# A change to a kernel

A Trainium2 kernel in Tile. Each change is traced through the code before it is run; then its result is given, and at the end why.

## The inputs

From the reference program:

~~~python
D_MODEL = 1024
BATCH = 1
SEQ = 2048
DEPTH = 1
DEC_BATCH = 8
DEC_SEQ = 16
PAST_LEN = 512
CHUNK = 64
SGU_CHUNK = 128
SB_BLOCK = 128
MIX_WIDTH = D_MODEL
SGU_WIDTH = MIX_WIDTH // 2
SGU_HEADS = 4
SGU_HEAD_DIM = SGU_WIDTH // SGU_HEADS
SB_WIDTH = MIX_WIDTH - SGU_WIDTH
SB_HEADS = 8
SB_HEAD_DIM = SB_WIDTH // SB_HEADS
D_FF = ((8 * D_MODEL // 3 + 127) // 128) * 128
CONV_WIDTH = 3
IN_WIDTH = 2 * SGU_WIDTH + 3 * SB_WIDTH
EPS = 1e-6
kernel_name = "hybrid_sgu_stickbreak_convffn_step"
_drawn_inputs = setup_inputs
def setup_inputs(seed: int = 0) -> dict:
    key = jax.random.key(seed)
    ks = jax.random.split(key, 24)
    n = lambda i, shape, s=1.0: jax.random.normal(ks[i], shape, jnp.float32) * s
    gain = lambda i, width: 1.0 + n(i, (DEPTH, width), 0.1)
    return {
        "x_prompt": n(0, (BATCH, SEQ, D_MODEL)),
        "x_sample": n(1, (DEC_BATCH, DEC_SEQ, D_MODEL)),
        "cache_sb_k": n(2, (DEPTH, DEC_BATCH, PAST_LEN, SB_HEADS, SB_HEAD_DIM)),
        "cache_sb_v": n(3, (DEPTH, DEC_BATCH, PAST_LEN, SB_HEADS, SB_HEAD_DIM)),
        "cache_ffn_conv": n(4, (DEPTH, DEC_BATCH, CONV_WIDTH - 1, 2 * D_FF)),
        "w_in": n(5, (DEPTH, D_MODEL, IN_WIDTH), D_MODEL ** -0.5),
        "g_pre_mix": gain(6, D_MODEL),
        "ln_v_g": gain(7, SGU_WIDTH),
        "ln_v_b": n(8, (DEPTH, SGU_WIDTH), 0.01),
        "w_spatial": n(9, (DEPTH, SGU_HEADS, SGU_CHUNK, SGU_CHUNK), SGU_CHUNK ** -0.5),
        "b_spatial": 1.0 + n(10, (DEPTH, SGU_HEADS, SGU_CHUNK), 0.1),
        "g_out_a": gain(11, SGU_WIDTH),
        "g_out_b": gain(12, SB_WIDTH),
        "w_out": n(13, (DEPTH, MIX_WIDTH, D_MODEL), MIX_WIDTH ** -0.5),
        "g_post_mix": gain(14, D_MODEL),
        "g_pre_ffn": gain(15, D_MODEL),
        "w_up": n(16, (DEPTH, D_MODEL, 2 * D_FF), D_MODEL ** -0.5),
        "conv_w": n(17, (DEPTH, CONV_WIDTH, 2 * D_FF), CONV_WIDTH ** -0.5),
        "conv_b": n(18, (DEPTH, 2 * D_FF), 0.01),
        "w_down": n(19, (DEPTH, D_FF, D_MODEL), D_FF ** -0.5),
        "g_post_ffn": gain(20, D_MODEL),
    }
def setup_inputs(seed=0):
    import zlib
    import numpy as np
    out = dict(_drawn_inputs(seed))
    spreads = {}
    factors = {'ln_v_b': 5.926, 'conv_b': 6.788}
    for name, (base, spread) in spreads.items():
        noise = np.random.default_rng([zlib.crc32(name.encode()), seed]).standard_normal(out[name].shape)
        drawn = base * np.exp(spread * noise) if base else spread * noise
        out[name] = __import__('jax').numpy.asarray(drawn.astype(out[name].dtype))
    for name, factor in factors.items():
        out[name] = (out[name] * factor).astype(out[name].dtype)
    return out
~~~

## The kernel

This version passes the check below. Parts that the changes do not touch are left out, as marked.

~~~python
from contextlib import ExitStack
import concourse.bass as bass
import concourse.tile as tile
from concourse import mybir
from concourse._compat import with_exitstack
F32 = mybir.dt.float32
F32R = mybir.dt.float32r
AF = mybir.ActivationFunctionType
ALU = mybir.AluOpType
PSUM = bass.MemoryType.PSUM
DRAM = bass.MemoryType.DRAM
P = 128
D = 1024
KD = D // P
SEQ = 2048
NSAMP = 128
NB, NS = 8, 16
TOK = SEQ + NSAMP
NTT = TOK // P
SGW = 512
HEADS, HD = 8, 64
PAST = 512
DFF = 2816
NF = DFF // P
# ... lines 25 to 31 stand in the diff
C_GPM, C_GOM, C_GPF, C_GOF = 0, 8, 16, 24
C_GA, C_GB = 32, 36
C_CW = 40
C_CB = C_CW + 3 * 2 * NF
C_N = C_CB + 2 * NF
@with_exitstack
def hybrid_kernel(ctx: ExitStack, tc: tile.TileContext, a: dict):
    nc = tc.nc
    dma = nc.sync.dma_start
    loaded = []
    def load(out, in_):
        with ExitStack() as c:
            if loaded:
                c.enter_context(tc.issue_after(loaded[-1]))
            loaded.append(dma(out, in_).ins)
    cpool = ctx.enter_context(tc.tile_pool(name="const", bufs=1, reuse_waits="tile"))
    dpool = ctx.enter_context(tc.tile_pool(name="dram", bufs=1, space=DRAM))
    ident = cpool.tile([P, P], F32, name="ident")
    ones = cpool.tile([P, P], F32, name="ones")
    mhalf = cpool.tile([P, 8], F32, name="mhalf")
    cvec = cpool.tile([P, C_N], F32, name="cvec")
# ... lines 53 to 56 left out
    nc.vector.tensor_copy(onesr, ones)
    masks = cpool.tile([P, NS], F32, name="masks")
    warm = cpool.tile([P, 1], F32, name="warm")
# ... lines 60 to 65 stand in the diff
            for i, (c0, c1) in enumerate(zip(cuts, cuts[1:])):
                sh = list(shape)
                sh[axis] = c1 - c0
                self.t.append(dpool.tile(sh, dt, name=f"{name}{i}").bitcast(F32))
        def parts(self, c0, c1):
            out = []
            for t, b0, b1 in zip(self.t, self.cuts, self.cuts[1:]):
                lo, hi = max(b0, c0), min(b1, c1)
                if lo < hi:
                    ix = [slice(None)] * self.axis + [slice(lo - b0, hi - b0)]
                    out.append((t[tuple(ix)], lo - c0, hi - c0))
            return out
    LATE = [0, PIECES[-1][0], TOK]
# ... lines 79 to 85 stand in the diff
    chains = []
    def tick():
        for g in list(chains):
            if next(g, StopIteration) is StopIteration:
                chains.remove(g)
    def finish():
        while chains:
            tick()
    def store(out, in_, then=None, wait=1):
        def chain():
            for _ in range(wait):
                yield
            stores.append(dma(out, in_).ins)
            if then is not None:
                stored.add(then)
        chains.append(chain())
    stored, stores = set(), []
    def drive(jobs, ready=(), more=()):
        more, nxt = list(more), []
# ... lines 105 to 116 left out
    def split(pool, src, shape, tag, bufs=None):
        hi = pool.tile(shape, F32R, tag=tag + "hi", name=tag + "hi", bufs=bufs)
        lo = pool.tile(shape, F32R, tag=tag + "lo", name=tag + "lo", bufs=bufs)
# ... lines 120 to 122 left out
    def weights(src, keep=None, out=None):
        wpool = wpools[-1]
        n = src.shape[1]
        wr = wpool.tile([P, KD, P], F32, tag="wr", name="wr", bufs=2)[:, :n]
# ... lines 127 to 129 left out
        hi, lo = out
# ... lines 131 to 143 left out
    def rstd_chain(pool, pspool, key, acc, n, width, shared=None, w=None):
# ... lines 145 to 148 left out
        out = pspool.tile([P, 512], F32, tag="st" + key, name="rb", bufs=1)
# ... lines 150 to 163 left out
        parts = 2 if w else 1
# ... lines 165 to 182 left out
        acc = pool.tile([P, 182], F32, tag="sqa" + key, name="sqa", bufs=1)
        for k0 in range(0, nk, 4):
# ... lines 185 to 187 left out
        return (yield from rstd_chain(pool, pspool, key, acc, n, width, w=182))[1]
    def sq_step(pool, key, acc, src, first, n, eng=None):
        if first:
            nc.scalar.activation(acc[:, :n], src, AF.Square)
        else:
            sq = pool.tile([P, TAIL if key == "y" else 384], F32, tag="sq1" + key, name="sq1", bufs=2)
            nc.scalar.activation(sq[:, :n], src, AF.Square)
            (eng or nc.gpsimd).tensor_tensor(out=acc[:, :n], in0=acc[:, :n], in1=sq[:, :n], op=ALU.add)
    held = set()
    def lock(key):
        while key in held:
            yield
        held.add(key)
    def mm3(ps, whi, wlo, ahi, alo, start, stop):
        nc.tensor.matmul(ps, lhsT=whi, rhs=ahi, start=start, stop=False)
        nc.tensor.matmul(ps, lhsT=whi, rhs=alo, start=False, stop=False)
        nc.tensor.matmul(ps, lhsT=wlo, rhs=ahi, start=False, stop=stop)
    kqs = ExitStack()
    kq, first = [], {}
    def open_kq():
        kq.append(kqs.enter_context(tc.tile_pool(name="p2k", bufs=1, reuse_waits="tile", side="right")))
    def load_keys(t, h, part):
        src, o0, o1 = k_s[h // 2].parts(NSAMP, TOK)[part]
        for hl in range(2):
            load(t.bitcast(F32)[hl * 64:hl * 64 + 64, o0:o1], src[hl, (h % 2) * 64:(h % 2 + 1) * 64])
# ... lines 213 to 221 stand in the diff
                    src[:, (h % 2) * 64:(h % 2 + 1) * 64].rearrange("j p n -> p j n"))
        return t
    with ExitStack() as c1:
        one = c1.enter_context(tc.tile_pool(name="p1c", bufs=1, reuse_waits="tile"))
        two = c1.enter_context(tc.tile_pool(name="p1b", bufs=2, reuse_waits="tile"))
        gat = c1.enter_context(tc.tile_pool(name="p1g", bufs=2, reuse_waits="tile"))
        prep = ExitStack()
        pre = prep.enter_context(tc.tile_pool(name="p1x", bufs=3, reuse_waits="tile", side="right"))
        wpools.append(c1.enter_context(tc.tile_pool(name="w1", bufs=2, reuse_waits="tile")))
        late = c1.enter_context(tc.tile_pool(name="p1l", bufs=2, reuse_waits="tile"))
        ps1 = c1.enter_context(tc.tile_pool(name="p1ps", bufs=6, space=PSUM, reuse_waits="tile"))
        ps1s = c1.enter_context(tc.tile_pool(name="p1st", bufs=1, space=PSUM, reuse_waits="tile"))
        def prep_chain(pc, H):
# ... lines 235 to 239 left out
            for k0 in range(0, KD, 4):
# ... lines 241 to 250 left out
                        yield
                sq_sum(pre, "p", acc, x[:, :, :n], k0 == 0, n)
                yield
# ... lines 254 to 282 stand in the diff
                        yield
                    fn()
                if len(H) < 4:
                    chains.append(chain())
                else:
                    fn()
            def feature(fw, evac):
                def run(w):
                    whi, wlo = w
                    ps = ps1.tile([P, 512], F32, tag="ps", name="psf")[:, :n]
                    for k in range(KD):
                        mm3(ps, whi[:, k], wlo[:, k], H[0][:, k, :n], H[1][:, k, :n], k == 0, k == KD - 1)
                        if k == 3:
                            tick()
                    evac(ps)
                return (lambda: weights(a["win_f"][fw])), run
            def token(which, evac):
                pss = []
                def fetch(k):
                    wk = gat.tile([P, 512], F32, tag="wk", name="wk", bufs=3)
                    load(wk, a["win_t"][which, k])
                    return split(gat, wk, [P, 512], "wk", bufs=3)
                def run(k, w):
                    whi, wlo = w
                    if k == 0:
                        pss.extend(ps1.tile([P, 512], F32, tag="ps", name="pst") for _ in range(ntile))
                    for i in range(ntile):
                        hi, lo = H[0][:, k, i * P:(i + 1) * P], H[1][:, k, i * P:(i + 1) * P]
                        nc.tensor.matmul(pss[i], lhsT=hi, rhs=whi, start=(k == 0), stop=False)
                        nc.tensor.matmul(pss[i], lhsT=hi, rhs=wlo, start=False, stop=False)
                        nc.tensor.matmul(pss[i], lhsT=lo, rhs=whi, start=False, stop=(k == KD - 1))
                    if k == KD - 1:
# ... lines 315 to 330 stand in the diff
                    bst = two.tile([P, 6], F32, tag="bst", name="bst")
                    nc.vector.bn_stats(out=bst, in_=vt)
# ... lines 333 to 336 left out
                    rs = two.tile([P, 1], F32, tag="rs", name="rs")
                    nc.gpsimd.tensor_tensor(out=rs, in0=ve, in1=mhalf[:, 0:1], op=ALU.pow)
                    yield
                    nc.vector.tensor_scalar(out=vt, in0=vt, scalar1=bag[:, 0:1], scalar2=rs[:, 0:1],
                                            op0=ALU.subtract, op1=ALU.mult)
# ... lines 342 to 349 stand in the diff
                vt = gat.tile([P, 512], F32, tag="vt", name="vt")
# ... lines 351 to 388 stand in the diff
                thl = late.tile([P, 2, 384], F32R, tag="thl", name="thl", bufs=3)[:, :, :n]
                if isq:
# ... lines 391 to 397 left out
                store((q_s if isq else k_s)[f].parts(c0, c0 + n)[0][0].rearrange("h p n -> p h n"),
                      thl.bitcast(F32), (ft, pi))
                if c0 == 0:
# ... lines 401 to 412 stand in the diff
        for pi in range(len(PIECES)):
            Hn = [] if pi + 1 < len(PIECES) else None
            jobs += piece_jobs(pi, H, Hn)
            if Hn is not None:
                H = Hn
        def early():
            while len(H) < 4:
                yield
            prep.close()
            open_kq()
            for g in (1, 0):
                first["K", g] = key_tile(g)
# ... lines 425 to 432 stand in the diff
            yield
            yield
# ... lines 435 to 442 stand in the diff
            tick()
        dma(ident, a["ident"])
        chains.append(load_consts())
# ... lines 446 to 556 stand in the diff
                if ("K", g) not in shared:
# ... lines 558 to 626 stand in the diff
        s0, n0, n1 = FBLK[fb]
        subs = [(o, min(182, n0 + n1 - o)) for o in range(0, n0 + n1, 182)]
# ... lines 629 to 641 left out
        nxt = fetch_x1(*subs[0])
# ... lines 643 to 659 left out
    ypool = ctx.enter_context(tc.tile_pool(name="y", bufs=1, reuse_waits="tile", side="right"))
    h2 = []
    with ExitStack() as c3:
        ains = [c3.enter_context(tc.tile_pool(name=f"p3a{i}", bufs=1, reuse_waits="tile")) for i in range(2)]
        two = c3.enter_context(tc.tile_pool(name="p3b", bufs=2, reuse_waits="tile"))
        ps3 = c3.enter_context(tc.tile_pool(name="p3ps", bufs=5, space=PSUM, reuse_waits="tile"))
        ps3s = c3.enter_context(tc.tile_pool(name="p3st", bufs=1, space=PSUM, reuse_waits="tile"))
        def mix_prep_chain(pi, A):
# ... lines 668 to 672 left out
            ob = []
            for f0, f1, pool in ((0, 3, ains[0]), (3, 4, two)):
                t = pool.tile([P, f1 - f0, 384], F32, tag="obr", name="ob", bufs=1)
                ob += [t[:, f, :n] for f in range(f1 - f0)]
# ... lines 677 to 683 stand in the diff
                sq_step(two, "x", acc, ob[f], f == 0, n, nc.vector)
            yield
# ... lines 686 to 697 left out
            def fetch(k):
                t = two.tile([P, 2, 384], F32, tag="x", name="x", bufs=3)
                (load if k < 6 else dma)(t[:, :, :n], a["xT"][:, k:k + 2, c0:c0 + n])
                x.append(t)
# ... lines 702 to 749 left out
                    st["sum"] = two.tile([P, 384], F32, tag="sumx", name="sumx")
# ... lines 751 to 753 left out
                ps = ps3.tile([P, 512], F32, tag="ps", name="psm")
# ... lines 755 to 777 left out
        jobs = []
# ... lines 779 to 784 left out
    with ExitStack() as c4:
        two = c4.enter_context(tc.tile_pool(name="p4b", bufs=2, reuse_waits="tile"))
        one = c4.enter_context(tc.tile_pool(name="p4c", bufs=1, reuse_waits="tile"))
        psu = c4.enter_context(tc.tile_pool(name="p4u", bufs=2, space=PSUM, reuse_waits="tile"))
        psd = c4.enter_context(tc.tile_pool(name="p4d", bufs=2, space=PSUM, reuse_waits="tile"))
# ... lines 790 to 794 left out
        NT = 726
        def block_jobs(fb, h2, h2n):
# ... lines 797 to 804 left out
                ps = psu.tile([P, 1024], F32, tag="pu", name="pu")
# ... lines 806 to 845 left out
            def down(f0, G, m, parts, w):
                dhi, dlo = w
                if f0 == 0 and m == 0:
                    st["acc"] = one.tile([P, KD, NT], F32, tag="acc", name="acc")
                acc = st["acc"]
                last = f0 + G == NF
                CS = [slice(0, 362), slice(362, NT)]
                if last and h2n is None:
                    CS = [slice(0, TAIL), slice(TAIL, NT)]
# ... lines 855 to 871 left out
                            st["sum", pi] = one.tile([P, TAIL], F32, tag=f"sumy{pi}", name="sumy")
# ... lines 873 to 878 left out
                def fetch():
                    if pi == 0:
                        if m == 0:
                            st["keep"] = hpool.tile([P, KD, 728], F32R, tag="hlo", name="wl").rearrange(
                                "p k n -> p (k n)")
                        n = G * P
                        out = None
                        if (m + 1) * 2 * n <= KD * 728:
                            out = [st["keep"][:, (2 * m + i) * n:(2 * m + i + 1) * n].rearrange(
                                "p (i n) -> p i n", i=G) for i in range(2)]
                        st["w", m] = weights(a["wdown"][m][:, f0:f0 + G], out=out)
                    return st["w", m]
# ... lines 891 to 907 left out
            def y_chain(acc, c, pi, ssum):
# ... lines 909 to 915 left out
                for k in range(KD):
                    o = acc[:, k, c]
                    xr = two.tile([P, 364], F32, tag="xr", name="xr", bufs=4)
# ... lines 919 to 924 left out
                    for (lo, gc, ln) in parts:
                        (nc.gpsimd if k % 2 else nc.vector).tensor_tensor(
                            out=xr[:, lo:lo + ln], in0=xr[:, lo:lo + ln], in1=o[:, lo:lo + ln], op=ALU.add)
                        store(a["o_yT"][k, :, gc:gc + ln], xr[:, lo:lo + ln], wait=0)
# ... lines 929 to 963 left out
        jobs = []
# ... lines 965 to 972 left out
def _layout(inputs):
# ... lines 974 to 978 left out
    def tiles(w):
        k, m = w.shape
        return w.reshape(k // P, P, m // P, P).transpose(2, 1, 0, 3)
    o = {}
# ... lines 983 to 989 stand in the diff
    o["wdown"] = tiles(i["w_down"][0])
    o["cvec"] = np.concatenate(
        [cols(i[n][0]) for n in ("g_pre_mix", "g_post_mix", "g_pre_ffn", "g_post_ffn", "g_out_a", "g_out_b")]
# ... lines 993 to 999 stand in the diff
    o["hist"] = i["cache_ffn_conv"][0].transpose(2, 0, 1).reshape(2 * NF, P, NB, 2).transpose(1, 0, 2, 3)
    o["ident"] = np.eye(P, dtype=f32)
# ... lines 1002 to 1020 left out
    kk = r["o_kT"].T
    v = r["o_v"]
    c = np.ascontiguousarray
    cs = r["o_cs"].transpose(2, 3, 1, 0).reshape(1, NB, 2, 2 * DFF)
# ... lines 1025 to 1029 left out
~~~

## The check

Each version is built for the chip and then run in the instruction-level simulator with its race detector on. The run must end, and the outputs must be finite and agree with the reference within bounds. A version can fail by a data race, a semaphore race, a deadlock, NaN or inf, wrong values, a read of memory that it has not written, or a refusal by the build. The simulator fills memory that was never written with NaN and refuses most reads of bytes that still belong to an earlier tile. Tile gives a tile its slot at its first write; tiles of one tag take their slots in the order in which the code first writes them, while other ready work may be reordered; a deadlock over slots is found when the kernel is built.

## Change 1, to the kernel above

~~~diff
--- before.py
+++ after.py
@@ -25,7 +25,7 @@
 EPS = 1e-6
 PIECES = [(0, 384), (384, 384), (768, 384), (1152, 384), (1536, 384), (1920, 256)]
 FBLK = [(0, 362, 364), (722, 364, 364), (1448, 364, 364)]
-ORDER = [0, 8, 9, 1, 10, 2, 11, 3, 12, 4, 13, 5, 14, 6, 15, 7]
+PAIRS = [0, 4, 1, 5, 2, 6, 3, 7]
 FGROUPS = [5, 5, 4, 4, 4]
 NPART = 2
 TAIL = 470
@@ -60,6 +60,7 @@
     nc.scalar.activation(warm, mhalf[:, 0:1], AF.Gelu_apprx_tanh)
     qs = cpool.tile([P, 2, 4, NSAMP], F32R, name="qs")
     ks = cpool.tile([P, 2, 4, NSAMP], F32R, name="ks")
+    rall = cpool.tile([P, NTT], F32, name="rall")
     class Scratch:
         def __init__(self, name, shape, axis, cuts, dt=F32):
             self.axis, self.cuts, self.t = axis, cuts, []
@@ -79,7 +80,8 @@
     q_s = [Scratch(f"q_s{f}_", [2, P, TOK], 2, LATE, F32R) for f in range(4)]
     k_s = [Scratch(f"k_s{f}_", [2, P, TOK], 2, LATE, F32R) for f in range(4)]
     v_s = Scratch("v_s", [TOK, 512], 0, LATE)
-    na_s = dpool.tile([2, 4, P, TOK], F32R, name="na_s")
+    va_s = Scratch("va_s", [TOK, 512], 0, LATE)
+    na_s = Scratch("na_s", [2, 4, P, TOK], 3, [p[0] for p in PIECES] + [TOK], F32R)
     ob_s = Scratch("ob_s", [4, P, TOK], 2, [0, NSAMP] + [NSAMP + c * 512 for c in range(1, 5)])
     x1_s = Scratch("x1_s", [KD, P, TOK], 2, [0, 768, 1536, TOK])
     wpools = []
@@ -213,9 +215,9 @@
     def key_tile(h):
         slot = 2 if h == HEADS - 1 else h % 3
         return kq[slot // 2].tile([P, SEQ], F32R, tag=f"K{slot}", name="K2", bufs=1)
-    def load_queries(h, c):
-        t = kq[0].tile([P, 2, 512], F32R, tag="Q", name="Q", bufs=4)
-        for src, o0, o1 in q_s[h // 2].parts(NSAMP + c * 512, NSAMP + (c + 1) * 512):
+    def load_queries(h, pr):
+        t = kq[0].tile([P, 2, 256], F32R, tag="Q", name="Q", bufs=5)
+        for src, o0, o1 in q_s[h // 2].parts(NSAMP + pr * 256, NSAMP + (pr + 1) * 256):
             for hl in range(2):
                 rows = slice(hl * 64, hl * 64 + 64)
                 load(t.bitcast(F32)[rows, :, o0:o1],
@@ -254,29 +256,18 @@
             r, rp = yield from rstd_chain(late, ps1s, "p", acc, n, D, w=384)
             rb = late.tile([P, 384], F32, tag="rb", name="rb")
             nc.vector.tensor_copy(rb[:, :n], rp[:, :n])
+            nc.vector.tensor_copy(rall[:, c0 // P:(c0 + n) // P], r[:, :n // P])
             H += [r, rb]
         lng = one.tile([P, 2, 512], F32, name="lng")
-        bsp = one.tile([P, 2, 4, P], F32, name="bsp")
-        wst = one.tile([P, 2, 4, P], F32, name="wst")
         def load_consts():
             yield
             dma(lng, a["ln"])
-            dma(bsp, a["bsp"])
-            nc.gpsimd.memset(wst, 0.0)
-            dma(wst[:, 1], a["wst"])
-            for b in range(NB):
-                dma(wst[b * NS:(b + 1) * NS, 0, :, b * NS:(b + 1) * NS], a["wst"][0:NS, :, 0:NS])
-            for i in range(2):
-                nc.gpsimd.affine_select(out=wst[:, i], in_=wst[:, i], pattern=[[0, 4], [1, P]],
-                                        compare_op=ALU.is_ge, fill=0.0, base=0, channel_multiplier=-1)
             yield
             dma(masks, a["masks"])
         def piece_jobs(pi, H, Hn):
             c0, n = PIECES[pi]
             ntile = n // P
             jobs = []
-            us_ = []
-            va = []
             def when_ready(fn):
                 def chain():
                     while len(H) < 4:
@@ -315,16 +306,10 @@
                         for i in range(ntile):
                             evac(i, pss[i])
                 return [(lambda k=k: fetch(k), lambda w, k=k: run(k, w)) for k in range(KD)]
-            def evac_u(f, ps):
-                if f == 0:
-                    us_.append(gat.tile([P, 4, 384], F32, tag="u", name="u"))
-                u = us_[0]
-                nc.vector.tensor_tensor(out=u[:, f, :n], in0=ps, in1=H[3][:, :n], op=ALU.mult)
-                nc.scalar.activation(u[:, f, :n], u[:, f, :n], AF.Gelu_apprx_tanh)
             def evac_va(i, ps):
                 vt = gat.tile([P, 512], F32, tag="va", name="va", bufs=4)
                 nc.scalar.activation(vt, ps, AF.Gelu_apprx_tanh, scale=H[2][:, i:i + 1])
-                va.append(vt)
+                r0 = c0 + i * P
                 def chain():
                     for _ in range(i):
                         yield
@@ -342,8 +327,9 @@
                     nc.vector.tensor_tensor(out=vt, in0=vt, in1=lng[:, 0], op=ALU.mult)
                     yield
                     nc.vector.tensor_tensor(out=vt, in0=vt, in1=lng[:, 1], op=ALU.add)
-                    if c0 + i * P == 0:
+                    if r0 == 0:
                         dma(a["o_sgv"], vt)
+                    store(va_s.parts(r0, r0 + P)[0][0], vt)
                 chains.append(chain())
             def evac_v(i, ps):
                 r0 = c0 + i * P
@@ -351,38 +337,6 @@
                 nc.scalar.activation(vt, ps, AF.Copy, scale=H[2][:, i:i + 1])
                 store(a["o_v"][r0:r0 + P], vt)
                 store(v_s.parts(r0, r0 + P)[0][0], vt)
-                if i == ntile - 1:
-                    chains.append(gate_chain())
-            def gate_chain():
-                u = us_[0]
-                for i in range(ntile):
-                    ps = ps1.tile([P, 4, P], F32, tag="ps", name="psg")
-                    kind = 0 if c0 + i * P == 0 else 1
-                    for h in range(4):
-                        nc.tensor.matmul(ps[:, h], lhsT=va[i][:, h * P:(h + 1) * P], rhs=wst[:, kind, h],
-                                         start=True, stop=True)
-                    mx = two.tile([P, 4, P], F32, tag="mx", name="mx", bufs=1)
-                    nc.vector.tensor_tensor(out=mx, in0=ps, in1=bsp[:, kind], op=ALU.add)
-                    us = u[:, :, i * P:(i + 1) * P]
-                    nc.vector.tensor_tensor(out=us, in0=us, in1=mx, op=ALU.mult)
-                yield
-                acc = two.tile([P, 384], F32, tag="sumg", name="sumg", bufs=1)
-                for f in range(4):
-                    sq_step(two, "g", acc, u[:, f, :n], f == 0, n, nc.vector)
-                yield
-                yield
-                ra = (yield from rstd_chain(two, ps1s, "g", acc, n, SGW, w=384))[1]
-                for f in range(4):
-                    nhl = late.tile([P, 2, 384], F32R, tag="thl", name="nhl", bufs=3)[:, :, :n]
-                    nc.vector.scalar_tensor_tensor(out=u[:, f, :n], in0=u[:, f, :n],
-                                                   scalar=cvec[:, C_GA + f:C_GA + f + 1], in1=ra[:, :n],
-                                                   op0=ALU.mult, op1=ALU.mult)
-                    nc.scalar.copy(nhl[:, 0], u[:, f, :n])
-                    nc.vector.tensor_tensor(out=nhl[:, 1], in0=u[:, f, :n], in1=nhl[:, 0].bitcast(F32),
-                                            op=ALU.subtract)
-                    store(na_s.bitcast(F32)[:, f, :, c0:c0 + n].rearrange("h p n -> p h n"), nhl.bitcast(F32))
-                    if f == 1:
-                        yield
             def evac_qk(ft, ps):
                 isq, f = ft < 4, ft % 4
                 tf = late.tile([P, 384], F32, tag="tf", name="tf")
@@ -401,12 +355,10 @@
                     nc.vector.tensor_copy((qs if isq else ks)[:, :, f], thl[:, :, :NSAMP].bitcast(F32))
                 if ft == 4 and Hn is not None:
                     chains.append(prep_chain(PIECES[pi + 1], Hn))
-            for f in range(4):
-                jobs.append(feature(f, lambda ps, f=f: when_ready(lambda: evac_u(f, ps))))
-            jobs += token(1, evac_va)
-            jobs += token(0, evac_v)
+            jobs += token(1, lambda i, ps: when_ready(lambda: evac_va(i, ps)))
+            jobs += token(0, lambda i, ps: when_ready(lambda: evac_v(i, ps)))
             for ft in (4, 5, 6, 7, 0, 1, 2, 3):
-                jobs.append(feature(4 + ft, lambda ps, ft=ft: evac_qk(ft, ps)))
+                jobs.append(feature(ft, lambda ps, ft=ft: evac_qk(ft, ps)))
             return jobs
         jobs = []
         H = H0 = []
@@ -425,8 +377,8 @@
             for g in range(2):
                 load_keys(first["K", g], g, 0)
                 yield
-                for c in (2, 0):
-                    first["Q", g, c] = load_queries(g, c)
+                for pr in (PAIRS[1], PAIRS[0]):
+                    first["Q", g, pr] = load_queries(g, pr)
                     yield
             while (4, len(PIECES) - 1) not in stored:
                 yield
@@ -435,8 +387,8 @@
             for g in range(2):
                 load_keys(first["K", g], g, 1)
                 yield
-        head = jobs[-24]
-        jobs[-24] = (head[0], lambda w: (chains.append(early()), head[1](w)))
+        head = jobs[-20]
+        jobs[-20] = (head[0], lambda w: (chains.append(early()), head[1](w)))
         ready = [jobs[0][0]()]
         chains.append(prep_chain(PIECES[0], H0))
         for _ in range(4):
@@ -446,111 +398,127 @@
         drive(jobs, ready)
         finish()
     with ExitStack() as c2:
-        sam = c2.enter_context(tc.tile_pool(name="p2s", bufs=1, reuse_waits="tile"))
+        fil = c2.enter_context(tc.tile_pool(name="p2f", bufs=1, reuse_waits="tile"))
         c2.push(kqs)
         two = c2.enter_context(tc.tile_pool(name="p2b", bufs=2, reuse_waits="tile"))
         kq.append(two)
-        psz = c2.enter_context(tc.tile_pool(name="p2z", bufs=4, space=PSUM, reuse_waits="tile"))
-        pst = c2.enter_context(tc.tile_pool(name="p2t", bufs=3, space=PSUM, reuse_waits="tile"))
+        psz = c2.enter_context(tc.tile_pool(name="p2z", bufs=3, space=PSUM, reuse_waits="tile"))
+        pst = c2.enter_context(tc.tile_pool(name="p2t", bufs=2, space=PSUM, reuse_waits="tile"))
         pso = c2.enter_context(tc.tile_pool(name="p2o", bufs=1, space=PSUM, reuse_waits="tile"))
-        def weigh(W, step, fill, hide):
-            big = W > 1024
-            s = two.tile([P, 2048 if big else 1024], F32, tag="sB" if big else "sS", name="s", bufs=3)
-            S = two.tile([P, 2056 if big else 1032], F32, tag="SB" if big else "SS", name="S")
+        psf = c2.enter_context(tc.tile_pool(name="p2g", bufs=2, space=PSUM, reuse_waits="tile"))
+        def weigh(W, step, fill, hide, carry):
+            s = two.tile([P, 1024], F32, tag="s", name="s", bufs=4)
+            S = two.tile([P, 1032], F32, tag="S", name="S", bufs=3)
             for c0 in range(0, W, step):
                 cn = min(step, W - c0)
                 z = psz.tile([P, 512], F32, tag="z", name="z")[:, :cn]
                 fill(z, c0, cn)
                 nc.scalar.activation(s[:, c0:c0 + cn], z, AF.Sigmoid)
-                if c0 + cn == W:
+                if hide and c0 + cn == W:
                     hide(s)
                 nc.gpsimd.tensor_scalar(out=S[:, c0:c0 + cn], in0=s[:, c0:c0 + cn], scalar1=-1.0, scalar2=1.0,
                                         op0=ALU.mult, op1=ALU.add)
-            nc.gpsimd.memset(S[:, W:W + 1], 1.0)
+            if carry is None:
+                nc.gpsimd.memset(S[:, W:W + 1], 1.0)
+            else:
+                nc.gpsimd.tensor_copy(S[:, W:W + 1], carry)
             R = S[:, 0:W][:, ::-1]
-            nc.vector.tensor_tensor_scan(out=R, data0=R, data1=R, initial=1.0, op0=ALU.mult, op1=ALU.bypass)
+            nc.vector.tensor_tensor_scan(out=R, data0=R, data1=R, initial=1.0 if carry is None else carry,
+                                         op0=ALU.mult, op1=ALU.bypass)
             nc.vector.tensor_tensor(out=s[:, :W], in0=s[:, :W], in1=S[:, 1:W + 1], op=ALU.mult)
-            return s
-        def transposed(w, W, wT):
-            nb = (W + P - 1) // P
-            for j0 in range(0, nb, 4):
-                jn = min(4, nb - j0)
-                pt = pst.tile([P, 4, P], F32, tag="pt", name="pt")
-                full = 0
-                for j in range(jn):
-                    kn = min(P, W - (j0 + j) * P)
-                    nc.tensor.transpose(pt[:kn, j], w[:, (j0 + j) * P:(j0 + j) * P + kn], ident)
-                    if kn == P:
-                        full += 1
-                    else:
-                        nc.scalar.copy(wT[:kn, j0 + j], pt[:kn, j])
-                if full:
-                    nc.scalar.copy(wT[:, j0:j0 + full], pt[:, :full])
+            return s, S
         loaded.append(stores[-1])
         units = []
-        obs = sam.tile([P, 4, NSAMP], F32, name="obs")
-        sam.tile([P, 176], F32, name="pad")
+        obs = fil.tile([P, 4, NSAMP], F32, name="obs")
         def sample_unit(b):
             W = PAST + NS
+            H = W // 2
             st = {}
             def pre():
-                qb = sam.tile([P, 2, 640], F32R, tag="qb", name="qb")
-                nc.gpsimd.memset(qb.bitcast(F32), 0.0)
+                qb = [fil.tile([P, KD * P], F32R, tag=t, name="qb", bufs=2)[:, :640] for t in ("xh", "xl")]
                 for hl in range(2):
+                    nc.gpsimd.memset(qb[hl].bitcast(F32), 0.0)
                     for g in range(2):
                         rows = slice(g * 64, g * 64 + 64)
                         nc.vector.tensor_copy(
-                            qb[rows, hl].rearrange("p (k c) -> p k c", c=160)[:, :, g * NS:(g + 1) * NS],
+                            qb[hl][rows].rearrange("p (k c) -> p k c", c=160)[:, :, g * NS:(g + 1) * NS],
                             qs[rows, hl, :, b * NS:(b + 1) * NS].bitcast(F32))
-                vnew = sam.tile([NS, 512], F32, tag="vnew", name="vnew")
+                vnew = fil.tile([P, 512], F32, tag="va", name="vnew", bufs=2)[:NS]
                 load(vnew, v_s.parts(b * NS, (b + 1) * NS)[0][0])
-                khi = sam.tile([P, 4, W], F32R, tag="ckhi", name="ckhi")
-                klo = sam.tile([P, 4, W], F32R, tag="cklo", name="cklo")
-                kr = sam.tile([P, 4, 512], F32, tag="vc", name="kr")[:, :, :PAST]
-                load(kr, a["ckT"][b])
-                tc.keep_in_program_order(nc.scalar.copy(khi[:, :, :PAST], kr))
-                tc.keep_in_program_order(nc.vector.tensor_tensor(
-                    out=klo[:, :, :PAST], in0=kr, in1=khi[:, :, :PAST].bitcast(F32), op=ALU.subtract))
-                for hl, kk in enumerate((khi, klo)):
-                    nc.vector.tensor_copy(kk[:, :, PAST:], ks[:, hl, :, b * NS:(b + 1) * NS].bitcast(F32))
-                vc = sam.tile([P, 4, 512], F32, tag="vc", name="vc")
+                vc = fil.tile([P, 4, 512], F32, tag="ub", name="vc", bufs=2)
+                k = []
+                for c in range(2):
+                    k0, k1 = c * H, min((c + 1) * H, PAST)
+                    n = k1 - k0
+                    kr = fil.tile([P, 4 * H], F32, tag="xr", name="kr").rearrange("p (k n) -> p k n", k=4)[:, :, :n]
+                    load(kr, a["ckT"][b][:, :, k0:k1])
+                    hi, lo = (fil.tile([P, 4 * H], F32R, tag=f"fw{2 * c + i}", name=f"ck{i}").rearrange(
+                        "p (k n) -> p k n", k=4) for i in range(2))
+                    tc.keep_in_program_order(nc.scalar.copy(hi[:, :, :n], kr))
+                    tc.keep_in_program_order(nc.vector.tensor_tensor(
+                        out=lo[:, :, :n], in0=kr, in1=hi[:, :, :n].bitcast(F32), op=ALU.subtract))
+                    if n < H:
+                        for hl, kk in enumerate((hi, lo)):
+                            nc.vector.tensor_copy(kk[:, :, n:], ks[:, hl, :, b * NS:(b + 1) * NS].bitcast(F32))
+                    k.append((hi, lo))
                 load(vc, a["cv"][b])
-                st["k"], st["v"] = (qb, khi, klo), (vc, vnew)
+                st["k"], st["v"] = (qb, k), (vc, vnew)
             def weights_():
-                qb, khi, klo = st["k"]
+                qb, k = st["k"]
                 def fill(z, c0, cn):
+                    hi, lo = k[c0 // H]
                     for kt in range(4):
-                        q0, q1 = qb[:, 0, kt * P:(kt + 1) * P], qb[:, 1, kt * P:(kt + 1) * P]
-                        mm3(z, q0, q1, khi[:, kt, c0:c0 + cn], klo[:, kt, c0:c0 + cn], kt == 0, kt == 3)
+                        q0, q1 = (q[:, kt * P:(kt + 1) * P] for q in qb)
+                        mm3(z, q0, q1, hi[:, kt], lo[:, kt], kt == 0, kt == 3)
                 def hide(s):
                     nc.gpsimd.tensor_tensor(out=s[:, PAST:W], in0=s[:, PAST:W], in1=masks, op=ALU.mult)
-                st["w"] = weigh(W, W // 2, fill, hide)
+                st["w"] = weigh(W, H, fill, hide, None)[0]
             def transposes():
-                st["wT"] = sam.tile([P, 5, P], F32, tag="wTs", name="wT")
-                transposed(st["w"], W, st["wT"])
+                w = st["w"]
+                wT = st["wT"] = fil.tile([P, 8 * P], F32, tag="nhl", name="wTs").rearrange("p (j c) -> p j c", c=P)
+                pt = pst.tile([P, 4, P], F32, tag="pt", name="pt")
+                for j in range(4):
+                    nc.tensor.transpose(pt[:, j], w[:, j * P:(j + 1) * P], ident)
+                nc.scalar.copy(wT[:, :4], pt)
+                pt = pst.tile([P, 4, P], F32, tag="pt", name="pt")
+                nc.tensor.transpose(pt[:NS, 0], w[:, PAST:W], ident)
+                nc.scalar.copy(wT[:NS, 4], pt[:NS, 0])
             def values(part):
                 if part:
                     return
                 vc, vnew = st["v"]
-                po = pso.tile([P, 4, 64], F32, tag="po", name="po")
-                for kt in range(4):
-                    cs = slice(kt * P, (kt + 1) * P)
-                    for j in range(5):
-                        kn = P if j < 4 else NS
-                        nc.tensor.matmul(po[:, kt], lhsT=vc[:, j, cs] if j < 4 else vnew[:, cs],
-                                         rhs=st["wT"][:kn, j, (kt // 2) * 64:(kt // 2) * 64 + 64],
-                                         start=(j == 0), stop=(j == 4))
-                for kt in range(4):
-                    for g in range(2):
-                        o = (kt % 2) * 32 + g * NS
-                        nc.vector.tensor_copy(obs[g * 64:g * 64 + 64, kt, b * NS:(b + 1) * NS],
-                                              po[g * 64:g * 64 + 64, kt, o:o + NS])
+                wT = st["wT"]
+                po = pso.tile([P, 256], F32, tag="po", name="pos")[:, :P]
+                for j in range(5):
+                    kn = P if j < 4 else NS
+                    for kt in range(4):
+                        cs = slice(kt * P, (kt + 1) * P)
+                        nc.tensor.matmul(po[kt * 32:(kt + 1) * 32], lhsT=wT[:kn, j, kt * 32:(kt + 1) * 32],
+                                         rhs=vc[:, j, cs] if j < 4 else vnew[:, cs], start=(j == 0), stop=(j == 4))
+                o = fil.tile([P, 512], F32, tag="o", name="os", bufs=2)[:, :P]
+                nc.scalar.copy(o, po)
+                pt = pst.tile([P, 4, P], F32, tag="pt", name="pt")
+                nc.tensor.transpose(pt[:, 0], o, ident)
+                for g in range(2):
+                    rows = slice(g * 64, g * 64 + 64)
+                    nc.vector.tensor_copy(obs[rows, :, b * NS:(b + 1) * NS], pt[rows, 0].rearrange(
+                        "p (k c) -> p k c", c=32)[:, :, g * NS:(g + 1) * NS])
                 if b == NB - 1:
                     dma(ob_s.parts(0, NSAMP)[0][0].rearrange("f p n -> p f n"), obs)
             return pre, weights_, transposes, values
-        def prompt_unit(hp, t, g, shared):
-            W = P * (t + 1)
-            h, c = 2 * hp + g, t // 4
+        def sections(pr):
+            n = 2 * pr + 2
+            if n <= 8:
+                return [(0, n)]
+            left = 4 if n <= 12 else 8
+            return [(left, n), (0, left)]
+        def prompt_unit(hp, pr, sec, i, g, shared):
+            t = 2 * pr + i
+            b0, b1 = sections(pr)[sec]
+            n = min(b1, t + 1) - b0
+            own = b0 + n == t + 1
+            W = P * n
+            h, c = 2 * hp + g, pr // 2
             cs = slice(NSAMP + c * 512, NSAMP + (c + 1) * 512)
             st = {}
             def pre():
@@ -558,69 +526,186 @@
                     shared["K", g] = key_tile(h)
                     for part in range(2):
                         load_keys(shared["K", g], h, part)
-                if ("Q", g, c) not in shared:
-                    shared["Q", g, c] = load_queries(h, c)
+                if ("Q", g, pr) not in shared:
+                    shared["Q", g, pr] = load_queries(h, pr)
             def weights_():
-                if g == 0 and t == ORDER[2]:
+                if "V" not in shared and pr == PAIRS[1]:
                     shared["V"] = two.tile([P, 16, P], F32, tag="V", name="V", bufs=1)
                     for src, o0, o1 in v_s.parts(NSAMP, TOK):
                         load(shared["V"][:, o0 // P:o1 // P],
                              src[:, hp * P:(hp + 1) * P].rearrange("(j p) c -> p j c", p=P))
-                K2, Q = shared["K", g], shared["Q", g, c]
-                tq = (t % 4) * P
+                K2, Q = shared["K", g], shared["Q", g, pr]
                 def fill(z, c0, cn):
                     for j in range(2):
-                        nc.tensor.matmul(z, lhsT=Q[:, j, tq:tq + P], rhs=K2[:, c0:c0 + cn],
+                        nc.tensor.matmul(z, lhsT=Q[:, j, i * P:(i + 1) * P], rhs=K2[:, b0 * P + c0:b0 * P + c0 + cn],
                                          start=(j == 0), stop=(j == 1))
                 def hide(s):
                     nc.gpsimd.affine_select(out=s[:, W - P:W], in_=s[:, W - P:W], pattern=[[-1, P]],
                                             compare_op=ALU.is_gt, fill=0.0, base=0, channel_multiplier=1)
-                st["w"] = weigh(W, 512, fill, hide)
+                st["w"], S = weigh(W, 512, fill, hide if own else None, None if own else shared["left", t, g])
+                if b0:
+                    shared["left", t, g] = two.tile([P, 1], F32, tag="left", name="left", bufs=8)
+                    nc.vector.tensor_copy(shared["left", t, g], S[:, 0:1])
             def transposes():
-                if t % 2 == 0:
-                    big = t >= 8
-                    shared["T", t, g] = two.tile([P, 16 if big else 8, 2 * P], F32, tag="wTB" if big else "wTS",
-                                                 name="wT")
-                transposed(st["w"], W, shared["T", t - t % 2, g][:, :, (t % 2) * P:(t % 2 + 1) * P])
+                for j0 in range(b0, b0 + n, 4):
+                    jn = min(4, b0 + n - j0)
+                    if ("T", pr, j0, g) not in shared:
+                        shared["T", pr, j0, g] = two.tile([P, 4, 2 * P], F32, tag="wT", name="wT", bufs=6)
+                    pt = pst.tile([P, 4, P], F32, tag="pt", name="pt")
+                    for j in range(jn):
+                        nc.tensor.transpose(pt[:, j], st["w"][:, (j0 - b0 + j) * P:(j0 - b0 + j + 1) * P], ident)
+                    nc.scalar.copy(shared["T", pr, j0, g][:, :jn, i * P:(i + 1) * P], pt[:, :jn])
             def values(part):
-                if g == 0 or t % 2 == 0:
+                if g == 0 or i == 0:
                     return
-                cut = [(t + 1) * i // NPART for i in range(NPART + 1)]
-                if part == 0:
-                    st["po"] = pso.tile([P, 2 * P], F32, tag="po", name="po")
-                po = st["po"]
+                cut = [b0 + n * p // NPART for p in range(NPART + 1)]
+                if part == 0 and own:
+                    shared["po", pr] = pso.tile([P, 2 * P], F32, tag="po", name="po")
+                po = shared["po", pr]
                 for j in range(cut[part], cut[part + 1]):
                     q = slice(P if j == t else 0, 2 * P)
+                    last = j == (b1 - 1 if b0 == 0 else -1)
+                    first_ = own and j == b0
                     for gg in range(2):
+                        T = shared["T", pr, b0 + (j - b0) // 4 * 4, gg]
                         nc.tensor.matmul(po[gg * 64:gg * 64 + 64, q], lhsT=shared["V"][:, j, gg * 64:(gg + 1) * 64],
-                                         rhs=shared["T", t - 1, gg][:, j, q], start=(j == 0), stop=(j == t))
-                if part < NPART - 1:
+                                         rhs=T[:, (j - b0) % 4, q], start=first_, stop=last)
+                if part < NPART - 1 or b0:
                     return
                 if ("ob", c) not in shared:
                     shared["ob", c] = two.tile([P, 512], F32, tag="ob", name="ob")
                     shared["n", c] = 0
                 ob = shared["ob", c]
-                nc.vector.tensor_copy(ob[:, (t % 4 - 1) * P:(t % 4 + 1) * P], po)
+                nc.vector.tensor_copy(ob[:, (pr % 2) * 256:(pr % 2 + 1) * 256], po)
                 shared["n", c] += 1
                 if shared["n", c] == 2:
                     dma(ob_s.parts(cs.start, cs.stop)[0][0][hp], ob)
-            return pre, weights_, transposes, values
-        SAMPLES = [(hp, i) for hp in range(3) for i in (7, 11, 15)][:NB]
+            return pre, weights_, transposes, values, W
+        wst = fil.tile([P, 2, 4, P], F32, name="wst")
+        bst = fil.tile([P, 2, 4], F32, name="bst")
+        ga = fil.tile([P, 512], F32, name="ga")
+        def load_gating():
+            dma(bst, a["bst"])
+            dma(ga, a["ga"])
+            nc.gpsimd.memset(wst, 0.0)
+            dma(wst[:, 1], a["wst"])
+            for b in range(NB):
+                dma(wst[b * NS:(b + 1) * NS, 0, :, b * NS:(b + 1) * NS], a["wst"][0:NS, :, 0:NS])
+            for i in range(2):
+                nc.gpsimd.affine_select(out=wst[:, i], in_=wst[:, i], pattern=[[0, 4], [1, P]],
+                                        compare_op=ALU.is_ge, fill=0.0, base=0, channel_multiplier=-1)
+        def gate_chain(i, u):
+            kind = 0 if i == 0 else 1
+            vt = fil.tile([P, 512], F32, tag="va", name="va", bufs=2)
+            load(vt, va_s.parts(i * P, (i + 1) * P)[0][0])
+            yield
+            pm = psf.tile([P, 4, P], F32, tag="pf", name="pm")
+            for h in range(4):
+                nc.tensor.matmul(pm[:, h], lhsT=wst[:, kind, h], rhs=vt[:, h * P:(h + 1) * P], start=True, stop=True)
+            o = fil.tile([P, 512], F32, tag="o", name="o", bufs=2)
+            for h in range(4):
+                hs = slice(h * P, (h + 1) * P)
+                nc.vector.scalar_tensor_tensor(out=o[:, hs], in0=pm[:, h], scalar=bst[:, kind, h:h + 1],
+                                               in1=u[:, hs], op0=ALU.add, op1=ALU.mult)
+            six = two.tile([P, 6], F32, tag="six", name="six")
+            nc.vector.bn_stats(out=six, in_=o)
+            mv = two.tile([P, 2], F32, tag="mv", name="mv")
+            nc.vector.bn_aggr(out=mv, in_=six)
+            ms = two.tile([P, 1], F32, tag="ms", name="ms")
+            nc.vector.scalar_tensor_tensor(out=ms, in0=mv[:, 0:1], scalar=mv[:, 0:1], in1=mv[:, 1:2],
+                                           op0=ALU.mult, op1=ALU.add)
+            nc.vector.tensor_scalar(out=ms, in0=ms, scalar1=EPS, scalar2=None, op0=ALU.add)
+            rs = two.tile([P, 1], F32, tag="rs", name="rs")
+            nc.gpsimd.tensor_tensor(out=rs, in0=ms, in1=mhalf[:, 0:1], op=ALU.pow)
+            yield
+            nc.vector.scalar_tensor_tensor(out=o, in0=o, scalar=rs, in1=ga, op0=ALU.mult, op1=ALU.mult)
+            yield
+            pt = psf.tile([P, 4, P], F32, tag="pf", name="pn")
+            for h in range(4):
+                nc.tensor.transpose(pt[:, h], o[:, h * P:(h + 1) * P], ident)
+            nhl = fil.tile([P, 2, 4, P], F32R, tag="nhl", name="nhl")
+            nc.scalar.copy(nhl[:, 0], pt)
+            nc.vector.tensor_tensor(out=nhl[:, 1], in0=pt, in1=nhl[:, 0].bitcast(F32), op=ALU.subtract)
+            dst = na_s.parts(i * P, (i + 1) * P)[0][0]
+            for hl in range(2):
+                store(dst[hl].rearrange("f p n -> p f n"), nhl[:, hl].bitcast(F32))
+        def gating():
+            load_gating()
+            uw = []
+            for k in range(KD):
+                wr = fil.tile([P, 1056], F32, tag="xr", name="ur")[:, :512]
+                load(wr, a["win_u"][k])
+                w = fil.tile([P, 2, 528], F32R, tag=f"fw{k}", name="uw")[:, :, :512]
+                g = cvec[:, C_GPM + k:C_GPM + k + 1]
+                nc.scalar.activation(w[:, 0], wr, AF.Copy, scale=g)
+                nc.vector.scalar_tensor_tensor(out=w[:, 1], in0=wr, scalar=g, in1=w[:, 0].bitcast(F32),
+                                               op0=ALU.mult, op1=ALU.subtract)
+                uw.append(w)
+                yield
+            def fetch(i):
+                xr = fil.tile([P, 1056], F32, tag="xr", name="xr")[:, :KD * P].rearrange("p (k n) -> p k n", n=P)
+                load(xr, a["xT"][:, :, i * P:(i + 1) * P])
+                hi, lo = (fil.tile([P, KD * P], F32R, tag=t, name=t, bufs=2).rearrange("p (k n) -> p k n", n=P)
+                          for t in ("xh", "xl"))
+                nc.scalar.copy(hi, xr)
+                nc.vector.tensor_tensor(out=lo, in0=xr, in1=hi.bitcast(F32), op=ALU.subtract)
+                return hi, lo
+            x = fetch(0)
+            n = 0
+            for i in range(NTT):
+                if n == 0:
+                    n = m = 4 if i < 8 else 3
+                    ub = fil.tile([P, 4, 512], F32, tag="ub", name="ub", bufs=2)
+                nxt = fetch(i + 1) if i + 1 < NTT else None
+                ps = psf.tile([P, 512], F32, tag="pf", name="pu")
+                for k in range(KD):
+                    hi, lo, w = x[0][:, k], x[1][:, k], uw[k]
+                    nc.tensor.matmul(ps, lhsT=hi, rhs=w[:, 0], start=(k == 0), stop=False)
+                    nc.tensor.matmul(ps, lhsT=hi, rhs=w[:, 1], start=False, stop=False)
+                    nc.tensor.matmul(ps, lhsT=lo, rhs=w[:, 0], start=False, stop=(k == KD - 1))
+                    if k % 2:
+                        yield
+                nc.scalar.activation(ub[:, m - n], ps, AF.Copy, scale=rall[:, i:i + 1])
+                n -= 1
+                if n == 0:
+                    nc.scalar.activation(ub[:, :m], ub[:, :m], AF.Gelu_apprx_tanh)
+                    def rest(i=i, m=m, ub=ub):
+                        for j in range(m):
+                            yield from gate_chain(i - m + 1 + j, ub[:, j])
+                    chains.append(rest())
+                x = nxt
+        NSTEP = KD + NTT * 4
         for hp in range(4):
             shared = first if hp == 0 else {}
-            for i, t in enumerate(ORDER):
-                if (hp, i) in SAMPLES:
-                    units.append(sample_unit(SAMPLES.index((hp, i))))
-                for g in range(2):
-                    units.append(prompt_unit(hp, t, g, shared))
-        PRE, LAG = 4, 3
+            for b, pr in enumerate(PAIRS):
+                for sec in range(len(sections(pr))):
+                    for i in range(2):
+                        for g in range(2):
+                            units.append(prompt_unit(hp, pr, sec, i, g, shared))
+                if hp == 0:
+                    units.append(sample_unit(b) + (0,))
+                    begin = len(units)
+        PRE, LAG = 6, 3
         stages = [(0, -PRE, ()), (1, 0, ())]
         stages += [(3, LAG + 1 + part, (part,)) for part in reversed(range(NPART))]
         stages += [(2, LAG, ())]
+        begin += LAG + 1 + NPART
+        total = sum(u[4] for u in units[begin:-6])
+        fill_, done, steps = gating(), 0, 0
         for i in range(-PRE, len(units) + LAG + 1 + NPART):
             for stage, lag, args in stages:
                 if 0 <= i - lag < len(units):
                     units[i - lag][stage](*args)
+            if begin <= i < len(units):
+                done += units[i][4]
+                while steps * total < NSTEP * done and fill_:
+                    if next(fill_, StopIteration) is StopIteration:
+                        fill_ = None
+                    steps += 1
+                    tick()
+        while fill_ and next(fill_, StopIteration) is not StopIteration:
+            tick()
+        finish()
     wpools.append(ctx.enter_context(tc.tile_pool(name="w3", bufs=2, reuse_waits="tile", side="right")))
     hpool = ctx.enter_context(tc.tile_pool(name="h2", bufs=1, reuse_waits="tile", side="right"))
     def ffn_prep_chain(pool, pspool, fb, out, free):
@@ -677,7 +762,7 @@
                 for src, o0, o1 in ob_s.parts(c0, c0 + n):
                     dma(t[:, :, o0:o1], src[f0:f1].rearrange("f p n -> p f n"))
             for hl, t in enumerate((ahi, alo)):
-                dma(t.bitcast(F32)[:, 0:4, :n], na_s.bitcast(F32)[hl, :, :, c0:c0 + n].rearrange("f p n -> p f n"))
+                dma(t.bitcast(F32)[:, 0:4, :n], na_s.parts(c0, c0 + n)[0][0][hl].rearrange("f p n -> p f n"))
             yield
             acc = two.tile([P, 384], F32, tag="suma", name="suma", bufs=1)
             for f in range(4):
@@ -983,7 +1068,8 @@
     x = np.concatenate([i["x_sample"].reshape(NSAMP, D), i["x_prompt"].reshape(SEQ, D)], 0)
     o["xT"] = x.T.reshape(KD, P, TOK).transpose(1, 0, 2)
     w = i["w_in"][0]
-    o["win_f"] = tiles(np.concatenate([w[:, 0:512], w[:, 1024:2048]], 1))
+    o["win_f"] = tiles(w[:, 1024:2048])
+    o["win_u"] = w[:, 0:512].reshape(KD, P, 512)
     o["win_t"] = np.stack([w[:, 2048:2560], w[:, 512:1024]]).reshape(2, KD, P, 512)
     o["wout"] = tiles(i["w_out"][0])
     o["wup"] = tiles(i["w_up"][0])
@@ -993,7 +1079,8 @@
         + [cols(i["conv_w"][0].reshape(-1)), cols(i["conv_b"][0])], 1)
     o["ln"] = np.broadcast_to(np.stack([i["ln_v_g"][0], i["ln_v_b"][0]]), (P, 2, 512))
     bs = i["b_spatial"][0]
-    o["bsp"] = np.broadcast_to(np.stack([np.tile(bs[:, :NS], (1, NB)), bs]), (P, 2, 4, P))
+    o["bst"] = np.stack([np.tile(bs[:, :NS], (1, NB)), bs]).transpose(2, 0, 1)
+    o["ga"] = np.broadcast_to(i["g_out_a"][0], (P, 512))
     o["wst"] = i["w_spatial"][0].transpose(2, 0, 1)
     o["ckT"] = i["cache_sb_k"][0].transpose(0, 2, 3, 1).reshape(NB, 4, P, PAST).transpose(0, 2, 1, 3)
     o["cv"] = i["cache_sb_v"][0].reshape(NB, 4, P, 512).transpose(0, 2, 1, 3)
~~~

### Trace

**1. Hunks.**
- `PAIRS` replaces `ORDER`; `rall` [128,17] is added.
- Scratch: `va_s` is new and `na_s` becomes a cut Scratch.
- `load_queries` takes pairs of 256, with tag Q at 5 slots.
- Phase 1 loses u, the gate, `bsp` and `wst`. `when_ready` now wraps the token evacuations, and `jobs[-24]` becomes `jobs[-20]`.
- Phase 2: pool `fil`; PSUM pools of 3+2+1+2; `weigh` takes a `carry`.
- Samples borrow tags xh, xl, va, ub, xr, fw0–3, nhl, o.
- Prompt units split into sections with `left`, `wT`, `po`.
- `gating` is interleaved as filler, and PRE becomes 6.
- Phase 3 reads `na_s.parts`. The layout gains `win_u`, `bst`, `ga`.

**2. Phase 1.** A piece has 8+8+8=24 jobs, so `jobs[-20]` is job 4 of the last piece, as -24 of 28 was before. The `when_ready` lambda takes `i, ps` as parameters, so late binding is not an issue. Could six token banks block a seventh? A feature's first matmul waits for an evacuation, and that evacuation needs only H, not the feature. `rall[:, c0 // P:...]` covers columns 0–2 through 15–16, all 17, before phase 2.

**3. Space.** PSUM: 3+2+1+2 = 8 banks.
- `fil`: 2048+8192+8192+4096+16384+4224+33792+4096+4096+4096+32+2048 = 91296 bytes.
- K0, K1, Q: 26624.
- `two`: K2 8192, s 16384, S 12384, V 8192, wT 24576, ob 4096, small ones about 512: 74336.
- Visible constants: about 10.8 KB.

The total is about 203 KB against about 212,800 bytes usable, so it fits.

**4. Sections and carry.** For pr=4, n=10 gives (4,10) then (0,4). Unit i=1 has t=9, n=6, W=768. `S[:, 0:1]` after the reversed scan is the product over keys 4..9, and it goes to `left`. The second section puts it in `S[:, W:W+1]` and in `initial`, so each weight is s times the product of all later factors. Four `left` tiles are live of 8. W is at most 1024, so index 1024 lies inside S's 1032.

**5. wT.** Does i=1 need a block group that i=0 did not open? In the own section i=0 has 2pr+1-b0 blocks, an odd number, so both have the same groups of four; in the (0,left) section both have the same blocks. Block j==t is read only from column 128, which i=1 wrote. A section holds at most 4 tiles. At the iteration after a section's last transposes two more appear (6 in all); the next two come after part 1 of the old values. The slots suffice.

**6. po.** `start=first_` holds only for the own section at j==b0, over all 256 columns; `stop` is at b1-1 of the b0==0 section. The two gg halves lie in different quadrants. The next pair's part 0 is emitted after this pair's part 1. The sample follows a finished pair, so one bank serves.

**7. s, Q, V.** s of u is read by transposes at u+3, after weights u+3 has allocated: four live, `bufs=4`. Q for hp≥1: at iteration 10 pr4's two, pr1's two and pr5's first make five. At 11, pr4's g0 was last read by unit 10, so five again. From hp 1 on, V of the next hp is emitted five units after the last pr7 unit, before that unit's part 1. The load must wait for the old V's release; that part 1 needs nothing from the new V, so no cycle arises.

**8. K loads.** For hp 3, h=7 takes slot 2 from h=5, still read by unit v-1, while the load is emitted at v-5. Later loads queue behind it through `issue_after`, the filler's xr included. Do units v-5..v-1 need any of those? Their Q came earlier, and filler and units share no tag by then, since `begin` lies six units past the last sample. Filler waits; units proceed.

**9. Sample layout.** Column block k starts at 160k, so group kt sits at rows 32kt. The matmul writes `po[kt * 32:(kt + 1) * 32]`: partitions 0/32/64/96. The Trainium skill's TensorE page allows these starts, and its PSUM page makes clearing per quadrant, so four interleaved groups are independent. For j=4, K is 16 on both operands. The transposed `pt` gives [d, kt*32+g*16+s], matching the `obs` copy. Chunk 1 has n=248 plus 16 new keys, filling 264.

**10. Sample slots.** Samples stand at units 4, 13, 18, 27, 32, 41, 46, 55. With PRE=6, sample 18's `pre` is emitted at iteration 12, before sample 13's `weights_`. Its copy into fw0 therefore waits for matmuls emitted later. Is there a cycle? Sample 13's keys and qb (two slots of xh/xl) are already loaded, and its matmuls need only z banks. Those come from sigmoids of earlier units, which do not read the new fw tiles. By data and slots alone there is none.

**11. Program order.** The copies carry `keep_in_program_order`, whose body is not printed. Read most strictly, all later ScalarE work would stay behind the copy. Unit 12 needs one z bank and the sample two: three banks, enough. At sample 46, `pre` comes at iteration 40; unit 40 has W=1024, two z banks, and sample 41 needs two more. The second copy (fw2) would wait for a fourth z bank, whose sigmoid would stand behind it. That cycle exists only under the strictest reading; if the call only orders marked instructions, the sigmoids pass. The printed lines do not decide it.

**12. Gating.** `pm[:, h]` is `wst.T @ v`, giving [token, channel], so the bias is per partition from `bst` [128,2,4]. The VectorE op has one PSUM input. `ms` is mean² plus variance, the mean square. u is x times (gain·W), scaled by `rall`, then Gelu. Batches 4,4,3,3,3 make 17. A chain takes about 12 ticks per batch against 16 steps, and ub has two slots. `psf` holds pu beside pm or pn; pu does not depend on either. `load_gating` writes `wst`, `bst`, `ga` before any gate.

**13. DRAM.** `va_s` is cut at 1920, a multiple of 128. `na_s` is cut at PIECES, so both `parts(...)[0][0]` cover their range. Remaining stores are flushed by `finish()` before phase 3 reads.

**14. Weighing.** No wrong value, unwritten read or overflow turned up. The riskiest new access is the fw write of an early sample `pre`; step 10's independence of the earlier sample's matmuls closes it, short of the strict reading in step 11, which would give a deadlock at build. A pass is the likelier forecast, with deadlock as the alternative.

Verdict before the run: it passes the check (chance of passing: 66 in 100).

### Result

The version passed the check.

## Why change 1 passed

A near version deadlocked:

~~~text
DeadlockException: Deadlock detected!
Tile S_4293 (needed by I-4305, InstMemset from kernel.py::422) is waiting for a slot of tag 'S' (without tag= or offset=, a tile's tag is its name) of pool 'p2b' (bufs=3); all of that tag's slots are held by S_4198, S_4218, S_4238.
Tile qb_4654 (needed by I-4656, InstMemset from kernel.py::440) is waiting for a slot of tag 'xh' of pool 'p2f' (bufs=2); all of that tag's slots are held by qb_4266, qb_4470.
Tile qb_4655 (needed by I-4659, InstMemset from kernel.py::440) is waiting for a slot of tag 'xl' of pool 'p2f' (bufs=2); all of that tag's slots are held by qb_4267, qb_4471.
[cut]
~~~

From that version to this one (the hunks that bear on the fault; one other is left out):

~~~diff
--- before.py
+++ after.py
@@ -422,10 +422,10 @@
                 nc.gpsimd.memset(S[:, W:W + 1], 1.0)
             else:
-                nc.vector.tensor_copy(S[:, W:W + 1], carry)
+                nc.gpsimd.tensor_copy(S[:, W:W + 1], carry)
             R = S[:, 0:W][:, ::-1]
             nc.vector.tensor_tensor_scan(out=R, data0=R, data1=R, initial=1.0 if carry is None else carry,
                                          op0=ALU.mult, op1=ALU.bypass)
             nc.vector.tensor_tensor(out=s[:, :W], in0=s[:, :W], in1=S[:, 1:W + 1], op=ALU.mult)
-            return s, S[:, 0:1]
+            return s, S
         loaded.append(stores[-1])
         units = []
@@ -543,6 +543,8 @@
                     nc.gpsimd.affine_select(out=s[:, W - P:W], in_=s[:, W - P:W], pattern=[[-1, P]],
                                             compare_op=ALU.is_gt, fill=0.0, base=0, channel_multiplier=1)
-                st["w"], shared["left", t, g] = weigh(W, 512, fill, hide if own else None,
-                                                      None if own else shared["left", t, g])
+                st["w"], S = weigh(W, 512, fill, hide if own else None, None if own else shared["left", t, g])
+                if b0:
+                    shared["left", t, g] = two.tile([P, 1], F32, tag="left", name="left", bufs=8)
+                    nc.vector.tensor_copy(shared["left", t, g], S[:, 0:1])
             def transposes():
                 for j0 in range(b0, b0 + n, 4):
~~~

The easiest place to break is the carry between a pair's two sections. Pairs 4 to 7 run four units, (i, g), on the upper keys before any unit on the lower keys. Each leaves the product over its upper keys for a later unit.

The near version returned `S[:, 0:1]` from `weigh` and kept it in `shared["left", t, g]`, so each S stayed held until its second-section unit read it. Tag S has `bufs=3`. The fourth upper unit needs a fourth slot, and the readers that would free one come after it.

The message says this: S_4293, at the memset of the carry-less branch, waits while S_4198, S_4218 and S_4238 hold all three slots. These are likely the four upper units of pair 4. The `xh` and `xl` waits are likely downstream, since samples queued behind cannot finish and release qb.

In this version `nc.vector.tensor_copy(shared["left", t, g], S[:, 0:1])` moves the column to a [P, 1] tile of tag `left` with `bufs=8`. S is then released after its own unit, and at most four `left` tiles are live. The rule is in the code and the message: a slot returns only after its tile's last reader.

On a chip. No chip run of this version is shown, and a pass in the simulator leaves that open.

The trace in hindsight. The forecast was right. Step 4 came nearest: it follows the copy into `left` and counts "Four `left` tiles are live of 8", but does not say that the copy frees S; step 7 counts only s, not tag S with its three slots. Step 8 is false at "`begin` lies six units past the last sample": the last sample is unit 55 and begin is 56 + 6 = 62, seven past; its conclusion stands. Step 11 rested on an unprinted body; the pass settles that no build deadlock arises there. Steps 3 and 10 also come out as forecast.

To carry over. When a view of a rotating tile is kept for a later unit, count how many such tiles are live before the first reader and compare with that tag's bufs; a copy into a small tile of its own tag frees the large slot.
